# A change to a kernel

A Trainium2 kernel in raw Bass for eight cores. Each change is traced through the code before it is run; then its result is given, and at the end why.

## The inputs

From the reference program:

~~~python
D_MODEL = 1024
BATCH = 2
SEQ = 8192
DEPTH = 1
CHUNK = 64
N_LEFT_CHUNKS = 8
BAND = (N_LEFT_CHUNKS + 1) * CHUNK
MIX_WIDTH = D_MODEL
CONV_WIDTH = MIX_WIDTH // 2
ATTN_WIDTH = MIX_WIDTH - CONV_WIDTH
HEAD_DIM = 64
N_HEADS = ATTN_WIDTH // HEAD_DIM
CONV_KERNEL = 31
MAX_REL = 128
D_FF = 2816
FFN_CONV_KERNEL = 3
IN_COLS = 2 * CONV_WIDTH + 3 * ATTN_WIDTH
EPS = 1e-6
NEG_INF = -1e30
kernel_name = "chunk_causal_conformer_hybrid_block"
def setup_inputs(seed: int = 0) -> dict:
    key = jax.random.key(seed)
    ks = jax.random.split(key, 20)
    L = DEPTH
    nrm = jax.random.normal
    f32 = jnp.float32
    return {
        "x": nrm(ks[0], (BATCH, SEQ, D_MODEL), f32),
        "norm_mix_pre": 1.0 + 0.05 * nrm(ks[1], (L, D_MODEL), f32),
        "w_in": nrm(ks[2], (L, D_MODEL, IN_COLS), f32) * D_MODEL ** -0.5,
        "conv_dw_w": nrm(ks[3], (L, CONV_KERNEL, CONV_WIDTH), f32) * CONV_KERNEL ** -0.5,
        "conv_dw_b": 0.01 * nrm(ks[4], (L, CONV_WIDTH), f32),
        "conv_ln_g": 1.0 + 0.05 * nrm(ks[5], (L, CONV_WIDTH), f32),
        "conv_ln_b": 0.01 * nrm(ks[6], (L, CONV_WIDTH), f32),
        "rel_bias": 0.5 * nrm(ks[7], (L, N_HEADS, 2 * MAX_REL + 1), f32),
        "w_out": nrm(ks[8], (L, MIX_WIDTH, D_MODEL), f32) * MIX_WIDTH ** -0.5,
        "norm_mix_post": 1.0 + 0.05 * nrm(ks[9], (L, D_MODEL), f32),
        "norm_ffn_pre": 1.0 + 0.05 * nrm(ks[10], (L, D_MODEL), f32),
        "w_up": nrm(ks[11], (L, D_MODEL, 2 * D_FF), f32) * D_MODEL ** -0.5,
        "ffn_dw_w": nrm(ks[12], (L, FFN_CONV_KERNEL, 2 * D_FF), f32) * FFN_CONV_KERNEL ** -0.5,
        "ffn_dw_b": 0.01 * nrm(ks[13], (L, 2 * D_FF), f32),
        "w_down": nrm(ks[14], (L, D_FF, D_MODEL), f32) * D_FF ** -0.5,
        "norm_ffn_post": 1.0 + 0.05 * nrm(ks[15], (L, D_MODEL), f32),
    }
~~~

## The kernel

This version passes the check below. Parts that the changes do not touch are left out, as marked.

~~~python
import numpy as np
from contextlib import ExitStack
import concourse.bass as bass
import concourse.mybir as mybir
from concourse.bass_utils import run_bass_kernel_spmd
F32 = mybir.dt.float32
BF16 = mybir.dt.bfloat16
AF = mybir.ActivationFunctionType
ALU = mybir.AluOpType
D = 1024
NT = 21
NQ = 17
QC = NQ * 128
OWN = 2048
DFF = 2816
NH = 130
EPS = 1e-6
DEBUG = False
class Sched:
    def __init__(self, nc, es):
        self.nc = nc
        self.es = es
        self.eng = {"pe": nc.tensor, "act": nc.scalar, "dve": nc.vector,
                    "pool": nc.gpsimd, "sp": nc.sync}
        self.sem = {e: es.enter_context(nc.semaphore("s_" + e)) for e in self.eng}
        self.cnt = {e: 0 for e in self.eng}
        self.known = {e: {} for e in self.eng}
        self.res = {}
        self.dsem = {}
        self.ninst = {e: 0 for e in self.eng}
    def _need(self, e, tok, out):
        if tok is None:
            return
        sem, name, val, peng = tok
        if peng == "pe" and e == "pe":
            return
        if self.known[e].get(name, 0) >= val:
            return
        cur = out.get(name)
        if cur is None or cur[2] < val:
            out[name] = tok
    def _emit_waits(self, e, need):
        for name, tok in need.items():
            self.eng[e].wait_ge(tok[0], tok[2])
            self.known[e][name] = tok[2]
    def _deps(self, e, reads, writes):
        need = {}
        for r in reads:
            st = self.res.get(r)
            if st is not None:
                self._need(e, st["w"], need)
        for w in writes:
            st = self.res.get(w)
            if st is not None:
                self._need(e, st["w"], need)
                for t in st["r"].values():
                    self._need(e, t, need)
        self._emit_waits(e, need)
    def _record(self, tok, reads, writes):
        for r in reads:
            st = self.res.setdefault(r, {"w": None, "r": {}})
            cur = st["r"].get(tok[1])
            if cur is None or cur[2] < tok[2]:
                st["r"][tok[1]] = tok
        for w in writes:
            self.res[w] = {"w": tok, "r": {}}
    def op(self, e, fn, reads=(), writes=()):
        self._deps(e, reads, writes)
        ins = fn()
        self.cnt[e] += 1
        ins.then_inc(self.sem[e], 1)
        tok = (self.sem[e], "s_" + e, self.cnt[e], e)
        self._record(tok, reads, writes)
        self.ninst[e] += 1
        return tok
    def mm(self, fn, reads=(), writes=(), last=True):
        e = "pe"
        self._deps(e, reads, writes)
        ins = fn()
        self.ninst[e] += 1
        if last:
            self.cnt[e] += 1
            ins.then_inc(self.sem[e], 1)
            tok = (self.sem[e], "s_pe", self.cnt[e], e)
        else:
            tok = (self.sem[e], "s_pe", self.cnt[e] + 1, e)
        self._record(tok, reads, writes)
        return tok
    def dma(self, q, slot, fn, reads=(), writes=()):
        if slot not in self.dsem:
            self.dsem[slot] = [self.es.enter_context(self.nc.semaphore("d_" + slot)), 0]
# ... lines 92 to 101 left out
        return tok
    def fence(self, engines=("pe", "act", "dve", "pool", "sp")):
        toks = []
        for f in self.eng:
            if self.cnt[f] > 0:
                toks.append((self.sem[f], "s_" + f, self.cnt[f], f))
        for slot, ds in self.dsem.items():
            if ds[1] > 0:
                toks.append((ds[0], "d_" + slot, ds[1], None))
        for e in engines:
            need = {}
            for t in toks:
                if t[3] == e:
                    continue
                self._need(e, t, need)
            self._emit_waits(e, need)
def build_program():
    nc = bass.Bass("TRN2", target_bir_lowering=False)
    dr = lambda name, shape, dt=F32, kind="ExternalInput": nc.dram_tensor(name, shape, dt, kind=kind).ap()
# ... lines 121 to 134 left out
    h1s = nc.dram_tensor("h1s", [OWN, D], F32).ap()
    scr1 = nc.dram_tensor("scr1", [4, 16, 128, NH], BF16).ap()
    scr2 = nc.dram_tensor("scr2", [4, 16, 128, NH - 1], F32).ap()
    dbg = {}
    with ExitStack() as es:
        S = Sched(nc, es)
        big = es.enter_context(nc.sbuf_tensor("big", [128, 51200], F32))
        def view(off, shape, dt):
            n = int(np.prod(shape))
            esz = 4 if dt == F32 else 2
            nb = n * esz
            assert off % 4 == 0 and nb % 4 == 0 and off + nb <= 204800, (off, nb)
            ap = big[:, off // 4:(off + nb) // 4]
            if dt != F32:
                ap = ap.bitcast(dt)
            if len(shape) == 2:
                ap = ap.rearrange("p (a b) -> p a b", a=shape[0])
            elif len(shape) == 3:
                ap = ap.rearrange("p (a b c) -> p a b c", a=shape[0], b=shape[1])
            return ap
        def dump(name, ap, shape, dt, reads):
            if not DEBUG:
                return
            t = nc.dram_tensor("dbg_" + name, [128] + list(shape), dt, kind="ExternalOutput").ap()
            dbg[name] = t
            S.dma("sp", "dbg_" + name, lambda: nc.sync.dma_start(out=t, in_=ap), reads=reads)
# ... lines 161 to 172 left out
        def newstat(n=1):
            i = stat_i[0]
            stat_i[0] += n
            assert stat_i[0] <= 448
            return i
# ... lines 178 to 189 left out
        R_U = 20480
        R_CAT = 53312
        R_KQV = 88128
        R_HG = 148880
        R_T = 166528
        u2T = view(R_U, [8, 2052], BF16)
        conv_outT = view(R_CAT, [4, QC], BF16)
        attn_outT = view(R_CAT + 17408, [4, QC], BF16)
        kT = view(R_KQV, [4, NT * 128], BF16)
        qT = view(R_KQV + 21504, [4, QC], BF16)
# ... lines 200 to 202 left out
        mexp = view(11264, [8, 16], BF16)
        def rstd_from(ssq_col, out_col, n_feat, reads):
            tmp = newstat()
            S.op("pool", lambda: nc.gpsimd.tensor_scalar(out=stat[:, tmp:tmp + 1], in0=stat[:, ssq_col:ssq_col + 1],
                                                        scalar1=1.0 / n_feat, scalar2=EPS, op0=ALU.mult, op1=ALU.add),
                 reads=reads, writes=[("st", tmp)])
            S.op("pool", lambda: nc.gpsimd.tensor_tensor(out=stat[:, out_col:out_col + 1], in0=stat[:, tmp:tmp + 1],
                                                        in1=nh1, op=ALU.pow),
                 reads=[("st", tmp), "nh"], writes=[("st", out_col)])
        def rstd_act(ssq_col, out_col, n_feat, reads):
            tmp = newstat()
            S.op("act", lambda: nc.scalar.activation(out=stat[:, tmp:tmp + 1], in_=stat[:, ssq_col:ssq_col + 1], func=AF.Ln,
                                                     scale=1.0 / n_feat, bias=EPS),
                 reads=reads, writes=[("st", tmp)])
            S.op("act", lambda: nc.scalar.activation(out=stat[:, out_col:out_col + 1], in_=stat[:, tmp:tmp + 1], func=AF.Exp,
                                                     scale=-0.5),
                 reads=[("st", tmp)], writes=[("st", out_col)])
        with ExitStack() as psA:
            PP = [psA.enter_context(nc.psum_tensor("pp%d" % i, [128, 2, 512], F32)) for i in range(3)]
            pf = [PP[i // 2][:, i % 2, :] for i in range(6)]
            ptb2 = psA.enter_context(nc.psum_tensor("ptb2", [128, 2, 1024], BF16))
            ptb = [ptb2[:, i, :] for i in range(2)]
            pfi = [0]
            def nbank():
                i = pfi[0] % 6
                pfi[0] += 1
                return i
# ... lines 230 to 233 left out
            junk = view(R_T + 28672, [1024], BF16)
            S.op("pool", lambda: nc.gpsimd.memset(nh1, -0.5), writes=["nh"])
            w_in_v = w_in_d.rearrange("(k p) c -> p k c", p=128)
            for k in range(8):
                S.dma("pool", "w_in%d" % k, lambda k=k: nc.gpsimd.dma_start(out=W_in[:, k, 1536:2560], in_=w_in_v[:, k, 1536:2560]),
                      writes=[("W_in", k, 0)])
            def a1_late_setup():
                for k in range(8):
                    S.dma("pool", "w_inb%d" % k, lambda k=k: nc.gpsimd.dma_start(out=W_in[:, k, 0:1536], in_=w_in_v[:, k, 0:1536]),
                          writes=[("W_in", k, 1)])
                S.dma("pool", "c_wsh", lambda: nc.gpsimd.dma_start(out=wsh, in_=wsh_d.rearrange("p (a b) -> p a b", b=16)), writes=["wsh"])
                S.dma("pool", "c_mexp", lambda: nc.gpsimd.dma_start(out=mexp, in_=mexp_d.rearrange("p (a b) -> p a b", b=16)), writes=["mexp"])
                S.op("pool", lambda: nc.gpsimd.memset(V1[:, :, :, 64:65], 1.0), writes=["V1ones"])
                S.op("pool", lambda: nc.gpsimd.tensor_scalar(out=V1[:, 0:5, :, 64:65], in0=V1[:, 0:5, :, 64:65],
                                                            scalar1=flag[:, 0:1], scalar2=1e-30, op0=ALU.mult, op1=ALU.max),
                     reads=["flag", "V1ones"], writes=["V1ones"])
# ... lines 250 to 255 left out
            def a1_dma(ti):
                gi, j, w, lastj = tile_info[ti]
                if w < 4:
                    return
                xt = xt_ring[w % 4]
                S.dma("sp", "xt%d" % (w % 4), lambda: nc.sync.dma_start(out=xt, in_=xw[w * 128:(w + 1) * 128, :]),
                      writes=[("xt", w % 4)])
            def a1_s1a(ti):
                gi, j, w, lastj = tile_info[ti]
                xt = xt_ring[w % 4]; xk = ("xt", w % 4)
                ub = ub_ring[w % 4]; ubk = ("ub", w % 4)
                c_ssq, c_r = newstat(), newstat()
                S.op("act", lambda: nc.scalar.activation(out=junk, in_=xt, func=AF.Square, accum_out=stat[:, c_ssq:c_ssq + 1]),
                     reads=[xk], writes=["junk", ("st", c_ssq)])
                rstd_from(c_ssq, c_r, D, [("st", c_ssq)])
                S.op("dve", lambda: nc.vector.scalar_tensor_tensor(out=ub, in0=xt, scalar=stat[:, c_r:c_r + 1], in1=gb[0],
                                                                   op0=ALU.mult, op1=ALU.mult),
                     reads=[xk, ("st", c_r), ("gb", 0)], writes=[ubk])
            def a1_s1b(ti):
                gi, j, w, lastj = tile_info[ti]
                ub = ub_ring[w % 4]; ubk = ("ub", w % 4)
                pt = ptb[w % 2]; ptk = ("ptb", w % 2)
                for k in range(8):
                    S.mm(lambda k=k: nc.tensor.transpose(out=pt[:, k * 128:(k + 1) * 128], in_=ub[:, k * 128:(k + 1) * 128],
                                                         identity=ident_b),
                         reads=[ubk, "ident_b"], writes=[ptk], last=(k == 7))
            def a1_s2(ti):
                gi, j, w, lastj = tile_info[ti]
                ut = uT_ring[gi % 3]
                pt = ptb[w % 2]; ptk = ("ptb", w % 2)
                S.op("act", lambda: nc.scalar.copy(out=ut[:, :, j * 128:(j + 1) * 128],
                                                   in_=pt[:, :].rearrange("p (k t) -> p k t", k=8)),
                     reads=[ptk], writes=[("uT", gi % 3)])
            def a1_proj(gi, hooks):
                t0, nt, full = groups[gi]
                N = nt * 128
# ... lines 292 to 295 left out
                def maybe_hook():
                    nblk[0] += 1
                    if hooks and nblk[0] > 2:
                        hooks.pop(0)()
                def proj_block(col0, lo=0):
                    maybe_hook()
                    b = nbank()
                    for k in range(8):
                        S.mm(lambda k=k: nc.tensor.matmul(pf[b][:, :N - lo], lhsT=W_in[:, k, col0:col0 + 128],
                                                          rhs=ut[:, k, lo:N], start=(k == 0), stop=(k == 7)),
                             reads=[("W_in", k, 0 if col0 >= 1536 else 1), utk], writes=[("pf", b)], last=(k == 7))
                    return b
                if full:
                    lo = 96 if nt == 1 else 0
                    M = N - lo
                    n0 = (ct0 + lo - 96) // 16
# ... lines 312 to 333 left out
                for j in range(nt):
# ... lines 335 to 342 left out
                    if evac_flip[0] % 2 == 0:
                        S.op("act", lambda: nc.scalar.copy(out=V1[:, w, :, 0:64], in_=src), reads=[("pf", b)], writes=[("V1", w)])
                    else:
                        S.op("dve", lambda: nc.vector.tensor_copy(out=V1[:, w, :, 0:64], in_=src), reads=[("pf", b)], writes=[("V1", w)])
                    evac_flip[0] += 1
# ... lines 348 to 382 left out
            T = view(R_U, [192, 8, 16], BF16)
            hin = view(R_U + 49152, [64, NH], BF16)
            cf = view(R_T, [64, NH - 1], F32)
            E = view(R_HG, [8, 640], BF16)
# ... lines 387 to 393 left out
            def build_E(h):
                et = etmp[h % 4]; ek = ("etmp", h % 4)
                S.dma("sp", "et%d" % (h % 4), lambda: nc.sync.dma_start(out=et, in_=biasT_d[h]), reads=[("scr1", c) for c in range(4)],
                      writes=[ek])
                S.op("act", lambda: nc.scalar.activation(out=E[:, h, :], in_=et, func=AF.Exp), reads=[ek] + [("scr1", c) for c in range(4)],
                     writes=[("E", h)])
            def build_T(q):
                S.op("dve", lambda: nc.vector.tensor_tensor(
                    out=T[:, q * 24:(q + 1) * 24, :, :],
                    in0=wsh[:, q * 24:(q + 1) * 24, :].unsqueeze(2).to_broadcast([128, 24, 8, 16]),
                    in1=mexp.unsqueeze(1).to_broadcast([128, 24, 8, 16]), op=ALU.mult),
                     reads=["wsh", "mexp"], writes=[("T", q)])
            for q in range(8):
                build_T(q)
            for h in range(8):
                build_E(h)
            for u in range(22):
                blocks = [b_ for b_ in range(3 * u, min(3 * u + 3, 64))]
                nb = len(blocks)
                b = nbank()
                ps = pf[b][:, 0:3 * (NH - 1)].rearrange("p (j n) -> p j n", j=3)
                for j, blk in enumerate(blocks):
                    for m in range(3):
                        S.mm(lambda j=j, blk=blk, m=m, ps=ps: nc.tensor.matmul(
                            ps[:, j, (m // 2):NH - 1], lhsT=T[:, blk * 3 + m, :, :].rearrange("p c r -> p (c r)"),
                            rhs=hin[:, blk, (1 if m == 0 else 0):(NH if m == 0 else NH - 1 - m // 2)],
                            start=(m == 0), stop=(m == 2), skip_group_check=True),
                             reads=[("T", (blk * 3 + m) // 24), ("hin", blk // 16)], writes=[("pf", b)],
                             last=(m == 2 and j == nb - 1))
                if u % 2 == 0:
                    S.op("act", lambda ps=ps, u=u, nb=nb: nc.scalar.copy(out=cf[:, 3 * u:3 * u + nb, :], in_=ps[:, 0:nb, :]),
                         reads=[("pf", b)], writes=[("cfu", u)])
                else:
                    S.op("dve", lambda ps=ps, u=u, nb=nb: nc.vector.tensor_copy(out=cf[:, 3 * u:3 * u + nb, :], in_=ps[:, 0:nb, :]),
                         reads=[("pf", b)], writes=[("cfu", u)])
                for cc in range(4):
                    if (16 * cc + 15) // 3 == u:
                        for c8 in range(8):
                            S.dma("sp", "cfs%d" % cc, lambda cc=cc, c8=c8: nc.sync.dma_start(
                                out=scr2[cc][:, c8 * 16:(c8 + 1) * 16, :].rearrange("r p n -> r (p n)"),
                                in_=cf[c8 * 16:(c8 + 1) * 16, cc * 16:(cc + 1) * 16, :].rearrange("p b n -> p (b n)")),
                                  reads=[("cfu", u_) for u_ in range(16 * cc // 3, u + 1)], writes=[("scr2", cc, c8)])
            conv_done = [("T", q) for q in range(8)] + [("hin", c) for c in range(4)]
            st_done = [("cfu", u_) for u_ in range(22)]
            cfa = [view(20224 + c * 16 * (NH - 1) * 4, [16, NH - 1], F32) for c in range(4)]
            assert o <= 20224 and 20224 + 64 * (NH - 1) * 4 <= R_CAT
            for c in range(4):
                S.dma("sp", "cfl%d" % c, lambda c=c: nc.sync.dma_start(out=cfa[c], in_=scr2[c].rearrange("r p n -> p r n")),
                      reads=[("scr2", c, c8) for c8 in range(8)],
                      writes=[("cfa", c)] + [("cfn", g, c) for g in range(1, 6)] + conv_done)
            cb = view(R_T, [4, 512], BF16)
            csq = view(R_T + 4096, [4, 512], BF16)
            mean_of = [view(R_T + 8192 + i * 2048, [512], F32) for i in range(2)]
            var_of = [view(R_T + 12288 + i * 2048, [512], F32) for i in range(2)]
            def ln_parts(gi):
                t0, nt, full = groups[gi]
                halo = nt == 1
                R, NN = (2, 1) if halo else (16, 32)
                N = R * NN
                r0 = 14 if halo else 0
                n0 = 0 if halo else 1 + 32 * (gi - 2)
                b1, b2 = 4, 5
                cfn = [cfa[c][:, r0:r0 + R, n0:n0 + NN] for c in range(4)]
                rn = lambda ap: ap[:, :N].rearrange("p (r n) -> p r n", r=R)
                mean = mean_of[gi % 2]; mk = ("mean", gi % 2)
                var = rstdv = var_of[gi % 2]; vk = ("var", gi % 2)
                ck = lambda c: ("cfn", gi, c)
                parts = []
                def prep(c):
                    S.op("dve", lambda: nc.vector.tensor_scalar(out=cfn[c], in0=cfn[c], scalar1=cvec[:, c, 0:1],
                                                                scalar2=None, op0=ALU.add),
                         reads=[ck(c), "cvec"], writes=[ck(c)])
                    S.op("dve", lambda: nc.vector.tensor_copy(out=rn(cb[:, c, :]), in_=cfn[c]), reads=[ck(c)], writes=[("cb", c)] + st_done)
                    S.op("pool", lambda: nc.gpsimd.tensor_tensor(out=rn(csq[:, c, :]), in0=cfn[c], in1=cfn[c], op=ALU.mult),
                         reads=[ck(c)], writes=[("csq", c)] + st_done)
                for c in range(4):
                    parts.append(lambda c=c: prep(c))
                parts.append(lambda: None)
                def stats():
# ... lines 473 to 475 left out
                    for c in range(4):
                        S.mm(lambda c=c: nc.tensor.matmul(pf[b2][:, :N], lhsT=ones_b, rhs=csq[:, c, :N], start=(c == 0), stop=(c == 3)),
                             reads=["ones_b", ("csq", c)], writes=[("pf", b2)], last=(c == 3))
                    S.op("act", lambda: nc.scalar.mul(out=mean[:, :N], in_=pf[b1][:, :N], mul=1.0 / 512), reads=[("pf", b1)], writes=[mk] + st_done)
                    S.op("dve", lambda: nc.vector.tensor_tensor(out=var[:, :N], in0=mean[:, :N], in1=mean[:, :N], op=ALU.mult),
                         reads=[mk], writes=[vk] + st_done)
                    S.op("dve", lambda: nc.vector.scalar_tensor_tensor(out=var[:, :N], in0=pf[b2][:, :N], scalar=1.0 / 512, in1=var[:, :N],
                                                                       op0=ALU.mult, op1=ALU.subtract),
                         reads=[("pf", b2), vk], writes=[vk])
                    S.op("dve", lambda: nc.vector.tensor_scalar(out=var[:, :N], in0=var[:, :N], scalar1=0.0, scalar2=EPS, op0=ALU.max, op1=ALU.add),
                         reads=[vk], writes=[vk])
                parts.append(stats)
                def rstd():
                    S.op("act", lambda: nc.scalar.activation(out=var[:, :N], in_=var[:, :N], func=AF.Ln), reads=[vk], writes=[vk])
                    S.op("act", lambda: nc.scalar.activation(out=rstdv[:, :N], in_=var[:, :N], func=AF.Exp, scale=-0.5),
                         reads=[vk], writes=[vk])
                parts.append(rstd)
                def znorm(c):
                    S.op("pool", lambda: nc.gpsimd.tensor_tensor(out=cfn[c], in0=cfn[c], in1=rn(mean), op=ALU.subtract),
                         reads=[ck(c), mk], writes=[ck(c)])
                    S.op("dve", lambda: nc.vector.tensor_tensor(out=cfn[c], in0=cfn[c], in1=rn(rstdv), op=ALU.mult),
                         reads=[ck(c), vk], writes=[ck(c)])
                for c in range(4):
                    parts.append(lambda c=c: znorm(c))
                def silu():
                    for c in range(4):
                        o0 = 126 if halo else 128 + 512 * (gi - 2)
                        dst = conv_outT[:, c, o0:o0 + N].rearrange("p (n r) -> p r n", r=R)
                        src = cfn[c]
                        S.op("act", lambda c=c, dst=dst, src=src: nc.scalar.activation(
                            out=dst, in_=src, func=AF.Silu, scale=cvec[:, c, 1:2], bias=cvec[:, c, 2:3]),
                             reads=[ck(c), "cvec", ("coT", 4, "pad")] + conv_done, writes=[("coT", c, gi)])
                silus.append(silu)
                return parts
            S.op("pool", lambda: nc.gpsimd.memset(conv_outT[:, :, 0:126], 0.0), writes=[("coT", 4, "pad")] + conv_done)
            ln_hooks, silus = [], []
            for gi in range(1, 6):
                ln_hooks += ln_parts(gi)
            pT_ring = [view(5120 + i * 2048, [2, 512], BF16) for i in range(3)]
            attn_tok = view(11264, [4, 512], BF16)
            rden = view(15360, [8], F32)
            W_out = view(R_T + 20480, [8, 1024], BF16)
            w_out_v = w_out_d.rearrange("(k p) c -> p k c", p=128)
            a2_keys = st_done + [("etmp", 2), ("etmp", 3)]
            wout_loaded = [False]
            def load_wout():
                if wout_loaded[0]:
                    return
                wout_loaded[0] = True
                for k in range(8):
                    S.dma("pool", "w_out%d" % k, lambda k=k: nc.gpsimd.dma_start(out=W_out[:, k, :], in_=w_out_v[:, k, :]),
                          writes=[("W_out", k)] + a2_keys)
            obank = [ptb[i][:, :].bitcast(F32) for i in range(2)]
            LA = 2
            QL = 32
            S.op("pool", lambda: nc.gpsimd.memset(attn_outT[:, :, 0:128 - QL], 0.0), writes=[("aoT", 4, "pad")] + conv_done)
            old_consts = ["wsh", "mexp"]
            for gi, (n0, nt, full) in enumerate(groups):
                if not full:
                    continue
                if n0 == 4 and nt == 1:
                    kts = [4, 3, 2, 1, 0]
                    for hp in range(4):
                        si = hp
                        pp = PP[si % 2]
                        ppk = [("pf", 2 * (si % 2)), ("pf", 2 * (si % 2) + 1)]
                        pT = pT_ring[si % 3]; pk = ("pT", si % 3)
                        for hh in range(2):
                            p0 = hh * 64
                            for j, kt in enumerate(kts):
                                S.mm(lambda hh=hh, p0=p0, j=j, kt=kt: nc.tensor.matmul(
                                    pp[:, hh, j * QL:(j + 1) * QL], lhsT=kT[p0:p0 + 64, hp, kt * 128:(kt + 1) * 128],
                                    rhs=qT[p0:p0 + 64, hp, 128 - QL:128], start=(j == 0), stop=(j == 4), skip_group_check=True),
                                     reads=[("kT", hp, g) for g in range(6)] + [("qT", hp, g) for g in range(1, 6)],
                                     writes=ppk, last=(hh == 1 and j == 4))
                        S.op("act", lambda: nc.scalar.activation(out=pT[:, :, 0:5 * QL], in_=pp[:, :, 0:5 * QL], func=AF.Exp),
                             reads=ppk, writes=[pk] + old_consts)
                        ev = E[:, 2 * hp:2 * hp + 2, :].rearrange("p h (j x) -> p h j x", x=128)[:, :, :, 128 - QL:128]
                        S.op("dve", lambda: nc.vector.tensor_tensor(
                            out=pT[:, :, 0:5 * QL].rearrange("p h (j x) -> p h j x", x=QL),
                            in0=pT[:, :, 0:5 * QL].rearrange("p h (j x) -> p h j x", x=QL), in1=ev, op=ALU.mult),
                             reads=[pk, ("E", 2 * hp), ("E", 2 * hp + 1)], writes=[pk])
                        for hh in range(2):
                            h = 2 * hp + hh
                            for j, kt in enumerate(kts):
                                S.mm(lambda hh=hh, h=h, j=j, kt=kt: nc.tensor.matmul(
                                    obank[hh][0:QL, 0:65], lhsT=pT[:, hh, j * QL:(j + 1) * QL], rhs=V1[:, kt, h, :],
                                    start=(j == 0), stop=(j == 4), skip_group_check=True),
                                     reads=[pk, ("V1", kt), "V1ones"], writes=[("ptb", hh)], last=(j == 4))
                            rd = rden[0:QL, hh * 4:hh * 4 + 1]
                            rk = ("rden", hh)
                            S.op("dve", lambda hh=hh, rd=rd: nc.vector.reciprocal(out=rd, in_=obank[hh][0:QL, 64:65]),
                                 reads=[("ptb", hh)], writes=[rk])
                            S.op("dve", lambda hh=hh, rd=rd, h=h: nc.vector.tensor_tensor(
                                out=attn_tok[0:QL, 0, h * 64:(h + 1) * 64], in0=obank[hh][0:QL, 0:64],
                                in1=rd.to_broadcast([QL, 64]), op=ALU.mult),
                                 reads=[("ptb", hh), rk], writes=[("atok", h)] + old_consts)
                    pt = ptb[0]; ptk = ("ptb", 0)
                    for c in range(4):
                        S.mm(lambda c=c: nc.tensor.transpose(out=pt[:, c * QL:(c + 1) * QL], in_=attn_tok[0:QL, 0, c * 128:(c + 1) * 128],
                                                             identity=ident_b[0:QL, 0:QL]),
                             reads=[("atok", h_) for h_ in range(8)] + ["ident_b"], writes=[ptk], last=(c == 3))
                    S.op("act", lambda: nc.scalar.copy(out=attn_outT[:, :, 128 - QL:128],
                                                       in_=pt[:, 0:4 * QL].rearrange("p (c t) -> p c t", c=4)),
                         reads=[ptk, ("aoT", 4, "pad")], writes=[("aoT", 4)])
                    continue
                n1 = n0 + nt - 1
# ... lines 583 to 609 left out
                    if si + LA < len(steps):
                        emit_score(si + LA)
                    S.op("dve", lambda: nc.vector.tensor_tensor(out=pT[:, :, :Nq], in0=pT[:, :, :Nq],
                                                                in1=E[:, 2 * hp:2 * hp + 2, (a - kt) * 128:(bq - kt + 1) * 128], op=ALU.mult),
                         reads=[pk, ("E", 2 * hp), ("E", 2 * hp + 1)], writes=[pk])
                    for hh in range(2):
                        h = 2 * hp + hh
                        for n in range(a, bq + 1):
                            first = (kt == n0 - 4 and n == a)
                            lastmm = (kt == n1 and n == bq)
                            S.mm(lambda n=n, first=first, lastmm=lastmm, hh=hh, h=h: nc.tensor.matmul(
                                obank[hh][:, (n - n0) * 65:(n - n0) * 65 + 65], lhsT=pT[:, hh, (n - a) * 128:(n - a + 1) * 128],
                                rhs=V1[:, kt, h, :], start=first, stop=lastmm, skip_group_check=True),
                                 reads=[pk, ("V1", kt), "V1ones"], writes=[("ptb", hh)], last=(n == bq))
                    if kt == n1:
                        ov2 = ptb2[:, :, :].bitcast(F32)[:, :, 0:nt * 65].rearrange("p h (n d) -> p h n d", n=nt)
                        rd2 = rden[:, 0:8].rearrange("p (h n) -> p h n", h=2)[:, :, 0:nt]
                        S.op("dve", lambda: nc.vector.reciprocal(out=rd2.unsqueeze(3), in_=ov2[:, :, :, 64:65]),
                             reads=[("ptb", 0), ("ptb", 1)], writes=["rden2"])
                        S.op("dve", lambda: nc.vector.tensor_tensor(
                            out=attn_tok[:, 0:nt, 2 * hp * 64:(2 * hp + 2) * 64].rearrange("p n (h d) -> p h n d", h=2),
                            in0=ov2[:, :, :, 0:64], in1=rd2.unsqueeze(3).to_broadcast([128, 2, nt, 64]), op=ALU.mult),
                             reads=[("ptb", 0), ("ptb", 1), "rden2"], writes=[("atok", 2 * hp), ("atok", 2 * hp + 1)])
                for n in range(n0, n1 + 1):
                    pt = ptb[n % 2]; ptk = ("ptb", n % 2)
                    for c in range(4):
                        S.mm(lambda c=c, n=n, pt=pt: nc.tensor.transpose(out=pt[:, c * 128:(c + 1) * 128],
                                                                         in_=attn_tok[:, n - n0, c * 128:(c + 1) * 128], identity=ident_b),
                             reads=[("atok", h_) for h_ in range(8)] + ["ident_b"], writes=[ptk], last=(c == 3))
                    S.op("dve", lambda n=n, pt=pt: nc.vector.tensor_copy(out=attn_outT[:, :, (n - 4) * 128:(n - 3) * 128],
                                                                         in_=pt[:, 0:512].rearrange("p (c t) -> p c t", c=4)),
                         reads=[ptk], writes=[("aoT", n)])
            while ln_hooks:
                ln_hooks.pop(0)()
            for f in silus:
                f()
            dump("aoT", attn_outT, [4, QC], BF16, [("aoT", n) for n in range(4, NT)])
            S.fence()
            for i in range(1, 4):
                S.dma("act", "c_g%d" % i, lambda i=i: nc.scalar.dma_start(out=gb[i], in_=gvec_d[i:i + 1, :].partition_broadcast(128)),
                      writes=[("gb", i)])
            xt_ring = [view(R_KQV + 16384 + i * 4096, [1024], F32) for i in range(3)]
            h1_ring = [view(R_KQV + 28672 + i * 4096, [1024], F32) for i in range(4)]
            ub_ring = [view(R_KQV + 45056 + i * 2048, [1024], BF16) for i in range(2)]
            junk = view(R_KQV + 49152, [1024], BF16)
            S.op("pool", lambda: nc.gpsimd.memset(u2T[:, :, 2050:2052], 0.0), writes=["u2T_pad"])
            O_WD = R_CAT
            O_ACT = O_WD + 45056
            O_WR = O_ACT + 45232
            NRING = 8
            PF = 6
            wring = [view(O_WR + i * 2048, [8, 128], BF16) for i in range(NRING)]
            w_up_v = w_up_d.rearrange("(k p) c -> p k c", p=128)
            seq = []
            for H in range(2):
                for j in range(22):
                    seq.append((H, j, 0))
                    seq.append((H, j, 1))
            def load_wup(si):
                H, j, isval = seq[si]
                cbk = (22 + j) if isval else j
                slot = si % NRING
                S.dma("pool", "wup%d" % slot, lambda: nc.gpsimd.dma_start(out=wring[slot], in_=w_up_v[:, :, cbk * 128:(cbk + 1) * 128]),
                      writes=[("wring", slot)])
            for si in range(PF):
                load_wup(si)
            def a4_s0(i):
                w = i + 4
                xt = xt_ring[i % 3]
                S.dma("sp", "xt4%d" % (i % 3), lambda: nc.sync.dma_start(out=xt, in_=xw[w * 128:(w + 1) * 128, :]),
                      writes=[("xt4", i % 3)])
                pp = PP[i % 3]
                for half in range(2):
                    for k in range(8):
                        src = conv_outT if k < 4 else attn_outT
                        S.mm(lambda k=k, half=half, src=src: nc.tensor.matmul(
                            pp[:, half, :], lhsT=src[:, k % 4, i * 128:(i + 1) * 128],
                            rhs=W_out[:, k, half * 512:(half + 1) * 512], start=(k == 0), stop=(k == 7)),
                             reads=[("W_out", k)] + ([("coT", k, g) for g in range(1, 6)] if k < 4 else [("aoT", w), ("aoT", 4, "pad")]),
                             writes=[("pf", 2 * (i % 3) + half)], last=(k == 7))
            def a4_s1(i):
                pp = PP[i % 3]
                xt = xt_ring[i % 3]; xk = ("xt4", i % 3)
                h1 = h1_ring[i % 4]; hk = ("h1", i % 4)
                c_sum, c_r = newstat(), newstat()
                S.op("act", lambda: nc.scalar.activation(out=junk.rearrange("p (a b) -> p a b", a=2), in_=pp[:, :, :], func=AF.Square,
                                                         accum_out=stat[:, c_sum:c_sum + 1]),
                     reads=[("pf", 2 * (i % 3)), ("pf", 2 * (i % 3) + 1)], writes=["junk4", ("st", c_sum)])
                rstd_act(c_sum, c_r, D, [("st", c_sum)])
                for half in range(2):
                    S.op("dve", lambda half=half: nc.vector.scalar_tensor_tensor(
                        out=h1[:, half * 512:(half + 1) * 512], in0=pp[:, half, :], scalar=stat[:, c_r:c_r + 1],
                        in1=gb[1][:, half * 512:(half + 1) * 512], op0=ALU.mult, op1=ALU.mult),
                         reads=[("pf", 2 * (i % 3) + half), ("st", c_r), ("gb", 1)], writes=[hk])
                S.op("dve", lambda: nc.vector.tensor_tensor(out=h1, in0=h1, in1=xt, op=ALU.add),
                     reads=[hk, xk], writes=[hk])
            def a4_s2(i):
                h1 = h1_ring[i % 4]; hk = ("h1", i % 4)
                ub = ub_ring[i % 2]; ubk = ("ub4", i % 2)
                if i >= 1:
                    S.dma("sp", "h1w%d" % (i % 4), lambda: nc.sync.dma_start(out=h1s[(i - 1) * 128:i * 128, :], in_=h1),
                          reads=[hk], writes=[("h1s", i - 1)])
                c2, c2r = newstat(), newstat()
                S.op("act", lambda: nc.scalar.activation(out=junk, in_=h1, func=AF.Square, accum_out=stat[:, c2:c2 + 1]),
                     reads=[hk], writes=["junk4", ("st", c2)])
                rstd_act(c2, c2r, D, [("st", c2)])
                S.op("dve", lambda: nc.vector.scalar_tensor_tensor(out=ub, in0=h1, scalar=stat[:, c2r:c2r + 1], in1=gb[2],
                                                                   op0=ALU.mult, op1=ALU.mult),
                     reads=[hk, ("st", c2r), ("gb", 2)], writes=[ubk])
            def a4_s2b(i):
                ub = ub_ring[i % 2]; ubk = ("ub4", i % 2)
                pt = ptb[i % 2]; ptk = ("ptb", i % 2)
                for k in range(8):
                    S.mm(lambda k=k: nc.tensor.transpose(out=pt[:, k * 128:(k + 1) * 128], in_=ub[:, k * 128:(k + 1) * 128],
                                                         identity=ident_b),
                         reads=[ubk, "ident_b"], writes=[ptk], last=(k == 7))
            def a4_s3(i):
                pt = ptb[i % 2]; ptk = ("ptb", i % 2)
                ptv = pt[:, :].rearrange("p (k t) -> p k t", k=8)
                if i >= 1:
                    S.op("act", lambda: nc.scalar.copy(out=u2T[:, :, 2 + (i - 1) * 128:2 + i * 128], in_=ptv),
                         reads=[ptk], writes=[("u2T", i)])
                else:
                    S.op("act", lambda: nc.scalar.activation(out=u2T[:, :, 0:2], in_=ptv[:, :, 126:128], func=AF.Identity,
                                                             scale=flag[:, 0:1]),
                         reads=[ptk, "flag"], writes=[("u2T", 0)])
            for t in range(NQ + 5):
                if 0 <= t - 5 < NQ:
                    a4_s3(t - 5)
                if 0 <= t - 4 < NQ:
                    a4_s2b(t - 4)
                if 0 <= t - 3 < NQ:
                    a4_s2(t - 3)
                if 0 <= t - 1 < NQ:
                    a4_s1(t - 1)
                if t < NQ:
                    a4_s0(t)
            dump("u2T", u2T, [8, 2052], BF16, [("u2T", i) for i in range(NQ)] + ["u2T_pad"])
            S.fence()
        with ExitStack() as psB:
            PU = [psB.enter_context(nc.psum_tensor("pu%d" % i, [128, 3, 512], F32)) for i in range(2)]
            PD = psB.enter_context(nc.psum_tensor("pd", [128, 1024], F32))
            o = R_CAT
            W_down = view(o, [22, 1024], BF16); o += 45056
            act = view(o, [22, 1028], BF16); o += 45232
            assert o == O_WR
            o += NRING * 2048
            tA = [view(o + i * 4104, [3, 342], F32) for i in range(3)]; o += 3 * 4104
            tB = [view(o, [3, 342], F32)]; o += 4104
            h1r = [view(o + i * 4096, [1024], F32) for i in range(2)]; o += 8192
            ot = [view(o + i * 4096, [1024], F32) for i in range(2)]; o += 8192
            junk = view(o, [1024], BF16); o += 2048
            xsb = [view(o + i * 4128, [3, 344], F32) for i in range(2)]; o += 2 * 4128
            assert o <= 204800, o
            w_down_v = w_down_d.rearrange("(f p) c -> p f c", p=128)
            def emit_wdown(H):
                b0 = 1024 * H
                for i in range(8):
                    tile = H * 8 + i
                    if i % 2 == 0:
                        pdv, pdk = PD[:, :], "PD"
                    else:
                        pdv, pdk = PU[1][:, 0:2, :].rearrange("p a b -> p (a b)"), ("PU", 1)
                    for half in range(2):
# ... lines 774 to 779 left out
                    S.dma("sp", "h1r%d" % (tile % 2), lambda tile=tile, hr=hr: nc.sync.dma_start(out=hr, in_=h1s[tile * 128:(tile + 1) * 128, :]),
                          reads=[("h1s", tile)], writes=[hrk])
                    c_s, c_r = newstat(), newstat()
                    S.op("act", lambda c_s=c_s: nc.scalar.activation(out=junk, in_=pdv, func=AF.Square, accum_out=stat[:, c_s:c_s + 1]),
                         reads=[pdk], writes=["junkB", ("st", c_s)])
                    rstd_from(c_s, c_r, D, [("st", c_s)])
                    oo = ot[tile % 2]; ok = ("ot", tile % 2)
                    S.op("dve", lambda oo=oo, c_r=c_r: nc.vector.scalar_tensor_tensor(out=oo, in0=pdv, scalar=stat[:, c_r:c_r + 1], in1=gb[3],
                                                                                     op0=ALU.mult, op1=ALU.mult),
                         reads=[pdk, ("st", c_r), ("gb", 3)], writes=[ok])
                    S.op("dve", lambda oo=oo, hr=hr: nc.vector.tensor_tensor(out=oo, in0=oo, in1=hr, op=ALU.add),
                         reads=[ok, hrk], writes=[ok])
# ... lines 792 to 794 left out
            for si, (H, j, isval) in enumerate(seq):
                if si + PF < len(seq):
                    load_wup(si + PF)
                if si < 22:
                    S.dma("pool", "w_down%d" % si, lambda f=si: nc.gpsimd.dma_start(out=W_down[:, f, :], in_=w_down_v[:, f, :]),
                          writes=[("W_down", si)])
                b0 = 1024 * H
                cbk = (22 + j) if isval else j
                slot = si % NRING
                pu = PU[si % 2]; puk = ("PU", si % 2)
                for k in range(8):
                    for v in range(3):
                        S.mm(lambda k=k, v=v, pu=pu: nc.tensor.matmul(pu[:, v, 0:344], lhsT=wring[slot][:, k, :],
                                                                      rhs=u2T[:, k, b0 + 342 * v:b0 + 342 * v + 344],
                                                                      start=(k == 0), stop=(k == 7)),
                             reads=[("wring", slot)] + [("u2T", i_) for i_ in range(NQ)] + ["u2T_pad"],
                             writes=[puk], last=(k == 7 and v == 2))
                ta = tA[si % 3]; tak = ("tA", si % 3)
# ... lines 813 to 827 left out
                if not isval:
                    def tail(av=av, ta=ta, tak=tak, j=j):
                        S.op("act", lambda: nc.scalar.activation(out=av, in_=ta, func=AF.Gelu_apprx_tanh),
                             reads=[tak], writes=[("act", j)])
                else:
                    def tail(av=av, ta=ta, tak=tak, j=j):
                        S.op("dve", lambda: nc.vector.tensor_tensor(out=av, in0=av, in1=ta, op=ALU.mult),
                             reads=[tak, ("act", j)], writes=[("act", j)])
# ... lines 836 to 845 left out
_CACHE = {}
# ... lines 847 to 878 left out
def kernel(**inputs):
# ... lines 880 to 882 left out
    for c in range(8):
# ... lines 884 to 889 left out
        m["xw"] = xwin
        m["flag"] = np.full((128, 1), 1.0 if s > 0 else 0.0, np.float32)
        in_maps.append(m)
    if "nc" not in _CACHE:
# ... lines 894 to 903 left out
~~~

## The check

Each version is built for the chip and then run in the instruction-level simulator with its race detector on. The run must end, and the outputs must be finite and agree with the reference within bounds. A version can fail by a data race, a semaphore race, a deadlock, NaN or inf, wrong values, a read of memory that it has not written, or a refusal by the build. The simulator fills memory that was never written with NaN and refuses most reads of bytes that still belong to an earlier tile.

## Change 1, to the kernel above

~~~diff
--- before.py
+++ after.py
@@ -435,6 +435,9 @@
                                   reads=[("cfu", u_) for u_ in range(16 * cc // 3, u + 1)], writes=[("scr2", cc, c8)])
             conv_done = [("T", q) for q in range(8)] + [("hin", c) for c in range(4)]
             st_done = [("cfu", u_) for u_ in range(22)]
+            QL = 32
+            S.op("pool", lambda: nc.gpsimd.memset(conv_outT[:, :, 0:126], 0.0), writes=[("coT", 4, "pad")] + conv_done)
+            S.op("pool", lambda: nc.gpsimd.memset(attn_outT[:, :, 0:128 - QL], 0.0), writes=[("aoT", 4, "pad")] + conv_done)
             cfa = [view(20224 + c * 16 * (NH - 1) * 4, [16, NH - 1], F32) for c in range(4)]
             assert o <= 20224 and 20224 + 64 * (NH - 1) * 4 <= R_CAT
             for c in range(4):
@@ -507,7 +510,6 @@
                              reads=[ck(c), "cvec", ("coT", 4, "pad")] + conv_done, writes=[("coT", c, gi)])
                 silus.append(silu)
                 return parts
-            S.op("pool", lambda: nc.gpsimd.memset(conv_outT[:, :, 0:126], 0.0), writes=[("coT", 4, "pad")] + conv_done)
             ln_hooks, silus = [], []
             for gi in range(1, 6):
                 ln_hooks += ln_parts(gi)
@@ -527,8 +529,6 @@
                           writes=[("W_out", k)] + a2_keys)
             obank = [ptb[i][:, :].bitcast(F32) for i in range(2)]
             LA = 2
-            QL = 32
-            S.op("pool", lambda: nc.gpsimd.memset(attn_outT[:, :, 0:128 - QL], 0.0), writes=[("aoT", 4, "pad")] + conv_done)
             old_consts = ["wsh", "mexp"]
             for gi, (n0, nt, full) in enumerate(groups):
                 if not full:
@@ -641,7 +641,7 @@
                          reads=[ptk], writes=[("aoT", n)])
             while ln_hooks:
                 ln_hooks.pop(0)()
-            for f in silus:
+            for f in silus[:2]:
                 f()
             dump("aoT", attn_outT, [4, QC], BF16, [("aoT", n) for n in range(4, NT)])
             S.fence()
@@ -685,7 +685,7 @@
                         S.mm(lambda k=k, half=half, src=src: nc.tensor.matmul(
                             pp[:, half, :], lhsT=src[:, k % 4, i * 128:(i + 1) * 128],
                             rhs=W_out[:, k, half * 512:(half + 1) * 512], start=(k == 0), stop=(k == 7)),
-                             reads=[("W_out", k)] + ([("coT", k, g) for g in range(1, 6)] if k < 4 else [("aoT", w), ("aoT", 4, "pad")]),
+                             reads=[("W_out", k)] + ([("coT", k, 1 if i == 0 else 2 + (i - 1) // 4)] if k < 4 else [("aoT", w), ("aoT", 4, "pad")]),
                              writes=[("pf", 2 * (i % 3) + half)], last=(k == 7))
             def a4_s1(i):
                 pp = PP[i % 3]
@@ -695,7 +695,7 @@
                 S.op("act", lambda: nc.scalar.activation(out=junk.rearrange("p (a b) -> p a b", a=2), in_=pp[:, :, :], func=AF.Square,
                                                          accum_out=stat[:, c_sum:c_sum + 1]),
                      reads=[("pf", 2 * (i % 3)), ("pf", 2 * (i % 3) + 1)], writes=["junk4", ("st", c_sum)])
-                rstd_act(c_sum, c_r, D, [("st", c_sum)])
+                rstd_from(c_sum, c_r, D, [("st", c_sum)])
                 for half in range(2):
                     S.op("dve", lambda half=half: nc.vector.scalar_tensor_tensor(
                         out=h1[:, half * 512:(half + 1) * 512], in0=pp[:, half, :], scalar=stat[:, c_r:c_r + 1],
@@ -712,7 +712,7 @@
                 c2, c2r = newstat(), newstat()
                 S.op("act", lambda: nc.scalar.activation(out=junk, in_=h1, func=AF.Square, accum_out=stat[:, c2:c2 + 1]),
                      reads=[hk], writes=["junk4", ("st", c2)])
-                rstd_act(c2, c2r, D, [("st", c2)])
+                rstd_from(c2, c2r, D, [("st", c2)])
                 S.op("dve", lambda: nc.vector.scalar_tensor_tensor(out=ub, in0=h1, scalar=stat[:, c2r:c2r + 1], in1=gb[2],
                                                                    op0=ALU.mult, op1=ALU.mult),
                      reads=[hk, ("st", c2r), ("gb", 2)], writes=[ubk])
@@ -734,6 +734,8 @@
                                                              scale=flag[:, 0:1]),
                          reads=[ptk, "flag"], writes=[("u2T", 0)])
             for t in range(NQ + 5):
+                if t in (2, 6, 10):
+                    silus[2 + t // 4]()
                 if 0 <= t - 5 < NQ:
                     a4_s3(t - 5)
                 if 0 <= t - 4 < NQ:
~~~

### Trace

1. The diff, hunk by hunk.
 - Hunks 1 to 3: the `conv_outT` and `attn_outT` pad memsets and `QL` move ahead of the `cfl` loads.
 - Hunk 4: only `silus[:2]` runs before the fence.
 - Hunk 5: the `coT` read of `a4_s0` narrows to one group per tile.
 - Hunks 6 and 7: `rstd_act` becomes `rstd_from` in `a4_s1` and `a4_s2`, moving this from ACT to Pool.
 - Hunk 8: `silus[2]`, `silus[3]`, `silus[4]` run at t = 2, 6, 10 of the A4 loop. They read `cfa` and write `conv_outT`.

2. Do the moved memsets overwrite live conv data? `T` is 192*8*16*2 = 49152 bytes at 20480, so it ends at 69632 and covers the start of `conv_outT` (53312). Each memset has `writes=[...] + conv_done`, so `_deps` waits for the PE readers of every `("T", q)` and `("hin", c)`. The `cfl` loads also write `conv_done` and wait for the Pool token. The silus read `("coT", 4, "pad")`. Those waits close it.

3. Does each A4 tile name the right silu group? Tile 0 reads columns 0..127 and names gi=1, whose silu itself waits for the pad. Tiles 1..4 name gi=2, tiles 5..8 gi=3, tiles 9..12 gi=4, tiles 13..16 gi=5, matching `o0 = 128 + 512 * (gi - 2)`. Since `silus[0]` is gi=1, `silus[2]` is gi=3. It is issued at t=2 before tile 5 at t=5; gi=4 at t=6 before tile 9; gi=5 at t=10 before tile 13. Every key is recorded before its reader.

4. Are the `rstd_from` operands legal? They are SBUF columns of `stat` plus `nh1`, so GpSimd touches no PSUM. It waits for `("st", ssq_col)` and writes the column that DVE waits for. It allocates one `tmp`, as `rstd_act` does, so the 448 limit is unaffected.

5. Is `cfa` still intact once the silus run after the fence? `cfa` occupies 20224 to 20224 + 64*129*4 = 53248. `u2T` is `view(R_U, [8, 2052], BF16)`: 32832 bytes from 20480 to 53312. The two overlap almost entirely. Before the change every silu was issued before `S.fence()`, and `u2T` was written only after it.

6. The first `u2T` write after the fence is `S.op("pool", lambda: nc.gpsimd.memset(u2T[:, :, 2050:2052], 0.0), writes=["u2T_pad"])`. For k=0 its bytes are 20480 + 4100 = 24580 to 24584. Relative to `cfa[0]` that is 4356 bytes, or fp32 element 1089 = 8*129 + 57: c=0, r=8, n=57. For k=1 the offset is 8460 - 8256 = 204, element 51 of `cfa[1]`, r=0. Group gi=3 has `n0 = 33`, so it reads n = 33..64 over all 16 r. Both elements lie inside `cfn` of `silus[2]`.

7. Does anything order this Pool write with the ACT read at t=2? The silu names `("cfn", 3, c)`, `"cvec"`, `("coT", 4, "pad")` and `conv_done`; none has the memset's token, recorded only under `"u2T_pad"`. ACT's earlier A4 work is the `c_g` DMAs and the Square of `a4_s1(0)`, which waits for PE through `("pf", ...)`. The `rstd_from` of `a4_s1(0)` makes Pool wait for ACT, the opposite direction, and DVE waits for Pool. ACT's waits from the fence carry Pool's count from before the memset. The Trainium skill's architecture page says engines run in parallel and synchronise only through semaphores. Nothing therefore orders the two accesses.

8. Later deferred silus. At t=5 `a4_s3(0)` writes `u2T[:, :, 0:2]`; for k=0 this is element 64, n=64, in the already consumed gi=3. At t=6, after `silus[3]`, `a4_s3(1)` writes `u2T[:, :, 2:130]`; k=0 covers elements 65..128 of row 0, including n = 97..128, the gi=5 columns. `a4_s3(2)` to `a4_s3(4)` follow at t=7 to 9. `silus[4]` reads those columns only at t=10. The data of gi=5 is overwritten by bf16 activations on every schedule, without any key linking the accesses.

9. Weighing. The moved memsets, narrowed keys and Pool rstd hold. The fault met first is the Pool memset of the `u2T` pad against the ACT read in `silus[2]`: shared bytes and no wait. The gi=5 overwrite would also give wrong values, but it comes at t=6 to t=10. The race detector is forecast to report the unordered access first.

Verdict before the run: it fails with a data race (chance of passing: 2 in 100).

### Result

The version failed with a data race.

~~~text
RaceCondition: Single-core race (core 0)
READ(big) without proper synchronization with prior op WRITE(big) which is Pool instruction #118, but this READ is only synchronized with Pool instructions through #117.
Prior Instruction I-4876 :  PL Memset out=[dt.bfloat16@big_set+12290:[[102400, 128], [2052, 8], [1, 2]]] mode=Const constant=0  update:S[s_pool]++1
Current Instruction I-4933 : ACT Activation out=[dt.bfloat16@big_set+27296:[[102400, 128], [1, 16], [16, 32]]] in=[dt.float32@big_set+5089:[[51200, 128], [129, 16], [1, 32]], dt.float32@big_set+4354:[[51200, 128], [1, 1]], dt.float32@big_set+4353:[[51200, 128], [1, 1]], 0] func=ActivationFunctionType.Silu  update:S[s_act]++1
~~~

## Trying a fix

Steps 6 and 7 found this fault. Pool #118 is the `u2T_pad` memset: bf16 12290 is byte 24580. fp32 5089 is byte 20356, `cfa[0]` at n=33, so I-4933 is `silus[2]`. Repair: every cfa read precedes and orders every u2T write, step 8's included.

~~~diff
--- before.py
+++ after.py
@@ -653,5 +653,5 @@
             ub_ring = [view(R_KQV + 45056 + i * 2048, [1024], BF16) for i in range(2)]
             junk = view(R_KQV + 49152, [1024], BF16)
-            S.op("pool", lambda: nc.gpsimd.memset(u2T[:, :, 2050:2052], 0.0), writes=["u2T_pad"])
+            cfa_keys = [("cfn", g, c) for g in range(1, 6) for c in range(4)]
             O_WD = R_CAT
             O_ACT = O_WD + 45056
@@ -729,12 +729,12 @@
                 if i >= 1:
                     S.op("act", lambda: nc.scalar.copy(out=u2T[:, :, 2 + (i - 1) * 128:2 + i * 128], in_=ptv),
-                         reads=[ptk], writes=[("u2T", i)])
+                         reads=[ptk], writes=[("u2T", i)] + cfa_keys)
                 else:
                     S.op("act", lambda: nc.scalar.activation(out=u2T[:, :, 0:2], in_=ptv[:, :, 126:128], func=AF.Identity,
                                                              scale=flag[:, 0:1]),
-                         reads=[ptk, "flag"], writes=[("u2T", 0)])
+                         reads=[ptk, "flag"], writes=[("u2T", 0)] + cfa_keys)
             for t in range(NQ + 5):
-                if t in (2, 6, 10):
-                    silus[2 + t // 4]()
+                if t in (2, 3, 4):
+                    silus[t]()
                 if 0 <= t - 5 < NQ:
                     a4_s3(t - 5)
@@ -747,4 +747,5 @@
                 if t < NQ:
                     a4_s0(t)
+            S.op("pool", lambda: nc.gpsimd.memset(u2T[:, :, 2050:2052], 0.0), writes=["u2T_pad"] + cfa_keys)
             dump("u2T", u2T, [8, 2052], BF16, [("u2T", i) for i in range(NQ)] + ["u2T_pad"])
             S.fence()
~~~

The last silu is issued at t=4 and the first u2T write at t=5. The `cfn` keys make ACT and Pool wait for those reads. The pad is written after the loop, before the fence that precedes its readers. Tiles 5, 9 and 13 still find their `coT` keys recorded. No semaphore or memory is added, and the new waits point only to earlier work. The remaining risk is a buffer in left-out lines that overlaps `cvec` or `stat`. Chance of passing: 92 in 100.

The patched version passed the check.

The run confirms that the reported race is gone and that no second fault shows; the patched version was not run on a chip. The two buffers still share bytes, but the patch orders their accesses: the silus run at t = 2, 3, 4, and the `u2T` writes follow under shared keys. It gives up the spacing of two silus and the early pad memset. The memset also waits for the last `a4_s3` copy, though their columns are disjoint. No run tested a hunk alone.

## Why change 1 failed

`Sched` orders accesses by key, not by address; this rule comes from the code. Before the change every silu was issued ahead of `S.fence()`, so the Pool memset waited for the ACT reads although it names no key of theirs. Deferring the silus took that protection away.

A chip would be harmed too (not run). The architecture page states that engines run in parallel unless a semaphore orders them, so zeros can replace conv values before the Silu.

The trace in hindsight. Steps 5 to 7 decided it, and the message confirms the pair and the missing wait. Their numbers recount: 24580 - 20224 = 4356, element 1089 = 8*129 + 57; for k=1, 8460 - 8256 = 204, element 51. Step 8's second fault recounts too, but the run stopped earlier, so that overwrite was not shown by a run. The patched version does not have it: `silus[4]` is issued at t=4, before the first `a4_s3` at t=5. Its pass leaves no reported fault in the moved memsets, the narrowed `coT` keys or the Pool rstd of steps 2 to 4.

To carry over. When reads are deferred past a fence in a scheduler that orders by key, compare the byte range they read with every buffer written after the fence, and check that each overlapping write is issued after the deferred reads and waits for them, through a shared key, another wait or a later fence.
